# A change to a kernel

A Trainium2 kernel in raw Bass. Each change is traced through the code before it is run; then its result is given, and at the end why.

## The inputs

From the reference program:

~~~python
D_MODEL = 1024
BATCH = 1
SEQ = 128
DEPTH = 2
DEC_BATCH = 1
DEC_SEQ = 256
PAST_LEN = 128
GRID_W = 64
N_LAYERS_AB = (DEPTH + 1) // 2
N_LAYERS_C = DEPTH // 2
EPS = 1e-6
LRU_WIDTH = D_MODEL
LRU_BLOCKS = 8
LRU_C = 8.0
CONV_W = 4
CONV_PAD = (2, 1)
GDN_HEADS = 8
GDN_DK = 128
GDN_DV = 128
GDN_QKV = 2 * GDN_HEADS * GDN_DK + GDN_HEADS * GDN_DV
GDN_CHUNK = 64
GLA_HEADS = 4
GLA_DK = D_MODEL // 2 // GLA_HEADS
GLA_DV = D_MODEL // GLA_HEADS
GLA_RANK = 16
GLA_TAU = 16.0
GLA_CHUNK = 32
N_EXPERTS = 16
N_GROUPS = 4
TOP_K = 2
D_EXPERT = 512
AB_IN = 2 * LRU_WIDTH + GDN_QKV + GDN_HEADS * GDN_DV + 4 * GDN_HEADS
AB_MIX = LRU_WIDTH + GDN_HEADS * GDN_DV
C_IN = 2 * GLA_HEADS * GLA_DK + 2 * GLA_HEADS * GLA_DV + 2 * GLA_RANK
C_MIX = GLA_HEADS * GLA_DV
kernel_name = "hybrid_rglru_gdn_gla_moe_prefix_diffusion_step"
F32 = jnp.float32
~~~

The reference program's inputs, by name, type and shape:

~~~text
x_prompt: float32 [1, 128, 1024]
x_sample: float32 [1, 256, 1024]
state_lru: float32 [1, 1, 2, 1024]
state_gdn: float32 [1, 1, 2, 8, 128, 128]
state_gla: float32 [1, 1, 2, 4, 128, 256]
c: float32 [1, 1024]
c_ctx: float32 [1024]
ada_w: float32 [2, 1024, 6144]
ada_b: float32 [2, 6144]
norm1_g: float32 [2, 1024]
norm2_g: float32 [2, 1024]
final_norm_g: float32 [1024]
ab_w_in: float32 [1, 1024, 6176]
lru_conv_w: float32 [1, 4, 1024]
lru_conv_b: float32 [1, 1024]
lru_wa: float32 [1, 2, 8, 128, 128]
lru_ba: float32 [1, 2, 1024]
lru_wx: float32 [1, 2, 8, 128, 128]
lru_bx: float32 [1, 2, 1024]
lru_lam: float32 [1, 2, 1024]
gdn_conv_w: float32 [1, 4, 3072]
gdn_conv_b: float32 [1, 3072]
gdn_a_log: float32 [1, 2, 8]
gdn_dt_bias: float32 [1, 2, 8]
gdn_norm_g: float32 [1, 128]
ab_w_out: float32 [1, 2048, 1024]
gla_w_in: float32 [1, 1024, 3104]
gla_w2: float32 [1, 2, 16, 512]
gla_b2: float32 [1, 2, 512]
gla_norm_g: float32 [1, 256]
gla_w_out: float32 [1, 1024, 1024]
router_w: float32 [1024, 16]
router_b: float32 [16]
moe_w_gate: float32 [2, 16, 1024, 512]
moe_w_up: float32 [2, 16, 1024, 512]
moe_w_down: float32 [2, 16, 512, 1024]
~~~

## The kernel

This version passes the check below. Parts that the changes do not touch are left out, as marked.

~~~python
import concourse.bass as bass
from concourse import mybir
from contextlib import ExitStack
import numpy as np
P = 128
D = 1024
KD = D // P
T_PROMPT, T_SAMPLE = 128, 256
T = T_PROMPT + T_SAMPLE
NT = T // P
SEGS = ((0, 0, T_PROMPT), (1, T_PROMPT, T_SAMPLE))
GRID_W = 64
# ... lines 13 to 16 left out
DK = 128
E, DE = 16, 512
GLA_H, GLA_V = 4, 256
SUB = 32
SLOT = 2048
RING = 6
LEVELS = 7
CLAMP = 60.0
LRU_GATES = (4, 9, 14, 19)
LRU_FACTORS = tuple(b + 1 for b in LRU_GATES)
LRU_SCANS = tuple(b + 2 for b in LRU_GATES)
# ... lines 28 to 41 stand in the diff
        out[name] = (at, at + n)
        at += n
    return out, at
VC, NV = columns(_V)
CC, NCONST = columns(_C)
def constants():
    c = np.zeros((P, NCONST), np.float32)
    def put(name, a):
        c[:a.shape[0], CC[name][0]:CC[name][0] + a.shape[1]] = a
# ... lines 51 to 57 left out
    for d in range(2):
        for n in range(1, LEVELS):
            b = 2 ** n
            for col in range(64):
                first = (col // b) * 2 * b + (0 if d == 0 else b)
# ... lines 63 to 65 left out
    eh = np.zeros((P, H, 8))
    for h in range(H):
        eh[:, h, h] = eh[:, h, H + h] = 1.0
    put("ehead", eh.reshape(P, -1))
    put("sgn", np.repeat([1.0, -1.0], 64)[:, None])
    put("bwd", (np.arange(8) >= 4).astype(np.float32)[:, None])
# ... lines 72 to 77 stand in the diff
          ("moe1", 96)]
UNIT0, _n = {}, 0
for _name, _units in PHASES:
    UNIT0[_name] = _n
# ... lines 82 to 88 left out
def slot_bases():
    count, out = [0] * (2 * RING), {}
# ... lines 91 to 96 left out
BASE = slot_bases()
def build(nc, ws, vec, const, x_in, rw_in, tail_in, tail2_in, w2_in, lruw_in, s_gdn, s_gla, y_out, st_lru, st_gdn,
# ... lines 99 to 102 left out
    AX = mybir.AxisListType
    ctx = ExitStack()
    with ctx:
        def sb(name, shape):
            return ctx.enter_context(nc.sbuf_tensor(name, shape, F32))
        def sem(name):
            return ctx.enter_context(nc.semaphore(name))
        bank = [ctx.enter_context(nc.psum_tensor(f"bank{i}", [P, 512], F32)) for i in range(8)]
# ... lines 111 to 113 left out
        ring = sb("ring", [P, RING, SLOT])
        vecs = sb("vecs", [P, NV])
        cst = sb("cst", [P, NCONST])
# ... lines 117 to 126 stand in the diff
            return vecs[:, s + a:(e if b is None else s + b)]
        def cc(name, a=0, b=None, rows=P):
            s, e = CC[name]
            return cst[0:rows, s + a:(e if b is None else s + b)]
        ident, ones = cc("ident"), cc("ones").to_broadcast([P, P])
# ... lines 132 to 147 left out
        tk = carve(small)
# ... lines 149 to 162 left out
        tk = carve(work, WORK - 80)
        z1, z2, z3, z4 = tk(16), tk(16), tk(16), tk(16)
        sp = tk(16, 8, 2)
        slots = [ring[:, s, :] for s in range(RING)] + [work[:, s * SLOT:(s + 1) * SLOT] for s in range(RING)]
        normed, squares = mix[:, 0:KD, :], hT[:]
        tk = carve(work)
# ... lines 169 to 171 left out
        S = tk(2 * H * P, 2, H, P)
# ... lines 173 to 190 left out
        tk.at[0] = shared
# ... lines 192 to 199 left out
        tk.at[0] = shared
# ... lines 201 to 207 left out
        tk = carve(work, RING * SLOT)
        rt_s, rt_sel, rt_m, rt_a, rt_b, rt_o1, rt_o2, gates_ = (tk(48, 3, 16) for _ in range(8))
        rt_mx, rt_mn = tk(24, 12, 2), tk(24, 12, 2)
# ... lines 211 to 216 stand in the diff
        sg, hid, hidT = ([tk(DE) for _ in range(2)] for _ in range(3))
        assert tk.at[0] <= WORK, tk.at
        tk.at[0] = own
# ... lines 220 to 225 stand in the diff
        assert tk.at[0] <= WORK, tk.at
        htok = mix[:, KD:2 * KD, :].rearrange("p a b -> p (a b)").rearrange("p (t d) -> p t d", t=NT)
        accf = mix[:, 0:KD, :].rearrange("p a b -> p (a b)").rearrange("p (t d) -> p t d", t=NT)
        tk = carve(work)
# ... lines 230 to 327 left out
        gate_done = sem("gate_done")
        up_done = sem("up_done")
        sg_done = sem("sg_done")
        hid_done = sem("hid_done")
        htr_done = sem("htr_done")
        hidT_done = sem("hidT_done")
        down_done = sem("down_done")
# ... lines 335 to 361 left out
        routed = sem("routed")
        htok_read = sem("htok_read")
        x_scattered = sem("x_scattered")
        x_tok_loaded = [sem(f"x_tok{b}_loaded") for b in range(2)]
        y_tok_stored = [sem(f"y_tok{b}_stored") for b in range(2)]
        y_back = [sem(f"y_back{t}") for t in range(NT)]
        sel_done = sem("sel_done")
        x_turned = sem("x_turned")
        xg_read = sem("xg_read")
        p_y_read = sem("p_y_read")
        stored = sem("stored")
        loaded = [sem(f"slot{i}_loaded") for i in range(2 * RING)]
        free = [sem(f"slot{i}_free") for i in range(2 * RING)]
# ... lines 375 to 383 left out
        def bc3(a, n):
            return a.unsqueeze(2).to_broadcast([a.shape[0], a.shape[1], n])
        def bcm(a, n):
            return a.unsqueeze(1).to_broadcast([a.shape[0], n, a.shape[1]])
        @block.sync
        def _(sp):
# ... lines 390 to 392 left out
            def stream(phase, rounds, n_slots, step):
# ... lines 394 to 398 left out
                else:
                    for i in range(n_slots):
                        sp.wait_ge(free[i % RING], BASE[phase][i % RING] + 1 + i // RING)
                        sp.dma_start(slots[i % RING], ws[UNIT0[phase] + i]).then_inc(loaded[i % RING], 16)
# ... lines 403 to 405 left out
            with sp.Fori(0, HG) as g:
                def group_unit(i):
# ... lines 408 to 414 left out
                    sp.wait_ge(free[n], g * GROUP_USES[n] + (BASE["ab"][n] + 1 + i // RING))
                    sp.dma_start(slots[n], ws[unit]).then_inc(loaded[n], 16)
# ... lines 417 to 420 left out
                    sp.dma_start(st_gdn[g, d], S[:, d]).then_inc(state_saved, 16)
                sp.wait_ge(state_saved, g * 32 + 32)
# ... lines 423 to 433 stand in the diff
                for i in range(2 * RING):
                    if i == RING:
# ... lines 436 to 445 stand in the diff
            sp.dma_start(tw2, tail2_in).then_inc(tail_loaded, 16)
            sp.dma_start(w2sb, w2_in).then_inc(tail_loaded, 16)
            sp.dma_start(gS2, s_gla[0]).then_inc(gs_loaded, 16)
            with sp.Fori(0, 2) as r:
                for i in range(RING):
                    sp.wait_ge(free[i], r + (BASE["gla"][i] + 1))
                    sp.dma_start(slots[i], ws[r * RING + (UNIT0["gla"] + i)]).then_inc(loaded[i], 16)
# ... lines 453 to 456 left out
            sp.wait_ge(gs_loaded, 16 * (GLA_H + 1))
            sp.wait_ge(gs_saved, 16 * (GLA_H + 1))
            stream_experts(1)
# ... lines 460 to 466 stand in the diff
            mm, tr = pe.matmul, pe.transpose
            for i in range(2 * RING):
                pe.sem_inc(free[i], 1)
# ... lines 470 to 481 left out
            for i in range(ADA_FIRST):
                n = i % RING
                pe.wait_ge(loaded[n], 16 * (1 + i // RING))
                modulate(n, bank[i // 2][:, (i % 2) * 256:(i % 2) * 256 + 256], range(KD)).then_inc(free[n], 1)
# ... lines 486 to 501 left out
            with pe.Fori(0, HG) as g:
# ... lines 503 to 518 left out
                def to_tokens(j):
# ... lines 520 to 522 left out
                    src = kT[:, j, :] if j < 4 else vT[j % 2]
# ... lines 524 to 580 left out
                for stp in range(NT):
# ... lines 582 to 655 left out
                    for x, c, q, bk in both:
                        pe.wait_ge(v_read, g * 6 + (q0 + x + 1))
                        for h in range(H):
                            dst = bk[2][:, h * P:(h + 1) * P]
# ... lines 660 to 674 left out
            for m in range(KD):
                n = m % RING
                pe.wait_ge(loaded[n], 16 * (BASE["about"][n] + 1 + m // RING))
# ... lines 678 to 680 left out
                for k in range(2 * KD):
                    last = mm(bank[m % 2][:, 0:T], w[:, k, :], mix[:, k, :], start=(k == 0), stop=(k == 2 * KD - 1))
                    if k == 0 and m:
                        last.then_inc(free[(m - 1) % RING], 1)
                last.then_inc(out_done, 1)
            mean_square(1, free[(KD - 1) % RING])
            def experts(layer):
                pe.wait_ge(h_ready, 2 * layer + 2)
                for t in range(NT):
                    for k in range(KD):
                        last = mm(bank[7][:, t * E:(t + 1) * E], hT[:, k, t * P:(t + 1) * P], rw[:, k, :],
                                  start=(k == 0), stop=(k == KD - 1))
                last.then_inc(router_done, 1)
                for t in range(NT):
                    for half in range(2):
                        for j in range(4):
# ... lines 697 to 703 stand in the diff
                           start=(u == 0), stop=(u == t))
                for t in range(NT):
                    last = mm(bank[7][:, 64 + NT * E:64 + (NT + 1) * E], ones, rt_m[:, t, :], start=(t == 0),
# ... lines 707 to 713 stand in the diff
                with pe.If(full >= 1):
                    dense(layer)
            def picked(layer):
                phase = f"moe{layer}"
                def gather(e, bk):
                    pe.wait_ge(sel_done, e + 1 + 7 * layer)
                    for half in range(2):
                        for m in range(4):
                            for t in range(NT):
                                f = 4 * half + m
# ... lines 724 to 765 stand in the diff
                            last = mm(bank[5 + half][:], hidT1[:, j * P:(j + 1) * P],
                                      w[:, j % 2, half * 512:(half + 1) * 512], start=(j == 0), stop=(j == 3))
# ... lines 768 to 784 stand in the diff
                for t in range(NT):
                    pe.wait_ge(y_back[t], 32 * (layer + 1))
                    for half in range(2):
                        for j in range(4):
                            m = 4 * half + j
                            dst = bank[2 * t + half][:, j * P:(j + 1) * P]
# ... lines 791 to 795 left out
                for signal in (gate_done, up_done, htr_done):
                    pe.sem_inc(signal, 32)
                pe.sem_inc(down_done, 16)
            def dense(layer):
                phase = f"moe{layer}"
                with pe.Fori(0, E // 2) as ep:
                    def turn(n):
                        pe.wait_ge(hid_done, ep * 6 + (n + 1) + 48 * layer)
                        for j in range(DE // P):
                            last = tr(bank[4][:, j * P:(j + 1) * P], hid[n % 2][:, j * P:(j + 1) * P], ident)
                        last.then_inc(htr_done, 1)
                    def down(n):
                        so, t = n // 3 * RING, n % 3
# ... lines 809 to 821 left out
                    for n in range(6):
                        so, t = n // 3 * RING, n % 3
# ... lines 824 to 950 left out
        def _(act):
# ... lines 952 to 982 left out
            with act.Fori(0, HG) as g:
# ... lines 984 to 1061 left out
                for stp in range(NT):
# ... lines 1063 to 1074 left out
                    for x in range(2):
                        q, bk = quad[x], bank[3 * x:3 * x + 3]
                        act.wait_ge(n_tr, g * 6 + (q0 + x + 1))
                        A(q["L"].rearrange("p a b -> p (a b)"), bk[2][:], ACT.Copy).then_inc(l_done, 1)
                    for lv in range(LEVELS - 1):
                        for x in range(2):
                            q, bk = quad[x], bank[3 * x:3 * x + 3]
                            act.wait_ge(u_tr, g * 36 + (q0 * 6 + 2 * lv + x + 1))
                            A(q["Tm"].rearrange("p a b -> p (a b)"), bk[0][:], ACT.Copy).then_inc(t_done, 1)
                    for x in range(2):
                        q, bk = quad[x], bank[3 * x:3 * x + 3]
                        act.wait_ge(vnew_done, g * 6 + (q0 + x + 1))
                        A(q["L"].rearrange("p a b -> p (a b)"), bk[1][:], ACT.Copy).then_inc(v_read, 1)
# ... lines 1088 to 1094 left out
            def experts(layer):
                act.wait_ge(router_done, 3 * layer + 1)
                A(rt_s.rearrange("p a b -> p (a b)"), bank[7][:, 0:NT * E], ACT.Sigmoid).then_inc(router_sig, 1)
                act.wait_ge(router_done, 3 * layer + 2)
                for t in range(NT):
# ... lines 1100 to 1163 stand in the diff
                    def turned(n):
                        act.wait_ge(htr_done, ep * 6 + (n + 1) + 48 * layer)
                        A(hidT[n % 2], bank[4][:], ACT.Copy).then_inc(hidT_done, 1)
                    for n in range(6):
                        act.wait_ge(gate_done, ep * 6 + (n + 1) + 48 * layer)
                        A(sg[n % 2], bank[n % 2][:], ACT.Silu).then_inc(sg_done, 1)
# ... lines 1170 to 1172 left out
                act.wait_ge(hidT_done, 48 + 48 * layer)
            def gla():
                act.wait_ge(tail_done, 2)
                A(lrT, bank[7][:, 0:T], ACT.Copy).then_inc(glr_copied, 1)
# ... lines 1177 to 1228 left out
        def _(pool):
            TT = pool.tensor_tensor
            pool.wait_ge(rows_ready, 1)
            with pool.Fori(0, HG) as g:
                pool.wait_ge(group_start, g + 1)
                for j in range(8):
# ... lines 1235 to 1237 left out
                    src = qT[:, j, :] if j < 4 else kT[:, j - 4, :]
                    TT(sqb[j % 2], src, src, ALU.mult).then_inc(sq_pool, 1)
                pool.wait_ge(sq_pool, g * 8 + 8)
                pool.sem_inc(half_pool, 1)
                pool.wait_ge(cols_exp, g + 1)
                for stp in range(NT):
                    chunk = (stp, (0, 2, 1)[stp])
                    q0 = stp * 2
                    for x in range(2):
# ... lines 1247 to 1250 left out
                        TT(q["kdec"], kTok[:, c], bc3(ecols[:, 3, c, 4 * x:4 * x + 4], P), ALU.mult)
                        TT(q["vb"], vTok[:, c], bc3(ecols[:, 1, c, 4 * x:4 * x + 4], P), ALU.mult)
                        pool.wait_ge(exp_done, g * 6 + (q0 + x + 1))
                        TT(q["QK"], q["QK"], Qs[:, c], ALU.mult)
# ... lines 1255 to 1279 stand in the diff
            with pool.Fori(0, 2) as g:
                for hh in range(2):
# ... lines 1282 to 1296 left out
        def _(dve):
            V = nc.vector
            TT, TS, STT = V.tensor_tensor, V.tensor_scalar, V.scalar_tensor_tensor
# ... lines 1300 to 1323 left out
            def norm(n, permuted=False):
# ... lines 1325 to 1334 left out
                for k in range(KD):
                    for q, t0, tn in SEGS:
                        src, dst = normed[:, k, t0:t0 + tn], hT[:, k, t0:t0 + tn]
# ... lines 1338 to 1567 left out
            def route(layer):
# ... lines 1569 to 1591 left out
                for first, hot in ((True, rt_o1), (False, rt_o2)):
                    L(V.tensor_reduce(rt_k, rt_m, AX.X, ALU.max))
                    L(TT(rt_a, rt_m, bc3(rt_k, E), ALU.is_ge))
                    L(TT(rt_a, rt_a, bcm(cc("i16"), NT), ALU.mult))
                    L(V.tensor_reduce(rt_k, rt_a, AX.X, ALU.min))
                    L(TT(hot, bc3(rt_k, E), bcm(cc("i16"), NT), ALU.is_equal))
# ... lines 1598 to 1632 stand in the diff
                with dve.If(full >= 1):
                    dense(layer)
            def picked(layer):
                for e in range(2):
                    for t in range(NT):
                        last = TS(sel[e][:, t, :], places, rank[:, t, e:e + 1], None, ALU.is_equal)
                    last.then_inc(sel_done, 1)
                for k, hot in enumerate((rt_o1, rt_o2)):
                    TT(rt_b, gates_, hot, ALU.mult).then_inc(sel_done, 1)
                    dve.wait_ge(sel_done, 2 * k + 3 + 7 * layer)
                    V.tensor_reduce(rt_w[:, k, :], rt_b, AX.X, ALU.add).then_inc(sel_done, 1)
                    dve.wait_ge(sel_done, 2 * k + 4 + 7 * layer)
                for t in range(NT):
# ... lines 1646 to 1655 stand in the diff
                        for j in range(4):
                            m, q = 4 * half + j, min(t, 1)
                            xs = xT[:, m, t * P:(t + 1) * P]
                            last = STT(xs, bank[2 * t + half][:, j * P:(j + 1) * P], mod[layer][:, 40 + m, q:q + 1],
# ... lines 1660 to 1662 left out
                dve.sem_inc(hid_done, 32)
                dve.sem_inc(acc_done, 49)
            def dense(layer):
# ... lines 1666 to 1669 left out
                with dve.Fori(0, E // 2) as ep:
                    def add(n):
                        t = n % 3
                        dve.wait_ge(down_done, ep * 6 + (n + 1) + 48 * layer)
                        if t == 2:
                            dve.sem_inc(free[n // 3 * RING + 5], 1)
# ... lines 1676 to 1700 left out
            def gla():
# ... lines 1702 to 1711 left out
                for n in range(8):
                    for c in range(NT):
                        src, dst = gmin[:, n, c * P:(c + 1) * P], gabs[:, n, c * P:(c + 1) * P]
# ... lines 1715 to 1829 left out
    ws = np.concatenate([u for name, _ in PHASES for u in parts[name]])
# ... lines 1831 to 1834 left out
    def put(name, val):
        s, e = VC[name]
        vec[:val.shape[0], s:e] = val.reshape(val.shape[0], -1)
# ... lines 1838 to 1874 left out
    s_gla = np.zeros((GLA_H + 1, DK, 2, GLA_V), np.float32)
# ... lines 1876 to 1891 left out
~~~

## The check

Each version is built for the chip and then run in the instruction-level simulator with its race detector on. The run must end, and the outputs must be finite and agree with the reference within bounds. A version can fail by a data race, a semaphore race, a deadlock, NaN or inf, wrong values, a read of memory that it has not written, or a refusal by the build. The simulator fills memory that was never written with NaN and refuses most reads of bytes that still belong to an earlier tile.

## Change 1, to the kernel above

~~~diff
--- before.py
+++ after.py
@@ -28,14 +28,27 @@
 SUM_AT = tuple(range(6, 10)) + tuple(range(12, 16))
 SUM_LN = (11, 17)
 BIG = 1.0e30
-SMALL = 956 + 16 * 10 + 1024 + 16
-CAP = P
+SMALL = 956 + 16 * 5 + 1024 + 16
+CAP, NARROW = P, P // 2
+WIDE_AT = (0, 1, 3, 6, 9, 12)
+NARROW_AT = tuple(p for p in range(16) if p not in WIDE_AT)
+ORDER = WIDE_AT + NARROW_AT
+RANK_AT = tuple(ORDER.index(p) for p in range(16))
+ROW_AT = tuple(r * NARROW + min(r, len(WIDE_AT)) * (CAP - NARROW) for r in range(17))
+ROWS = ROW_AT[-1]
+BLANKS = ROWS * D // (P * 512)
+def narrow_banks():
+    out = {}
+    for p in NARROW_AT:
+        out[p] = 3 if out.get(p - 1) == 7 else 7
+    return out
+NARROW_BANK = narrow_banks()
 _V = [("c", 16), ("ada_b", 96), ("n1", 16), ("n2", 16), ("nf", 8), ("lcw", 32), ("lcb", 8), ("lba", 16),
       ("lbx", 16), ("lam", 16), ("gcw", 96), ("gcb", 24), ("gng", 1), ("h0", 16), ("glb", 8), ("glg", 2),
       ("rb", 16), ("arow", 1), ("trow", 1)]
 _C = [("ident", 128), ("ones", 1), ("neg_strict", 256), ("neg_incl", 256), ("pair", 256),
       ("lev", 768), ("fold", 2), ("ehead", 32), ("sgn", 1), ("bwd", 1), ("eps", 1), ("neg1", 1), ("i16", 16),
-      ("i4", 4)]
+      ("i4", 4), ("first", 16), ("place", 16)]
 def columns(table):
     at, out = 0, {}
     for name, n in table:
@@ -72,6 +85,8 @@
     put("eps", np.full((P, 1), EPS))
     put("neg1", np.full((P, 1), -1.0))
     put("i16", np.tile(np.arange(16.0) - 1024.0, (P, 1)))
+    put("first", np.tile(15.0 - np.arange(16.0) + np.array([65536.0, 32768.0] + [0.0] * 14), (P, 1)))
+    put("place", np.tile(np.array(ORDER) - 1024.0, (P, 1)))
     put("i4", np.tile(np.arange(4.0) - 1024.0, (P, 1)))
     return c
 PHASES = [("ada0", 24), ("ab", 48), ("about", 8), ("moe0", 96), ("gla", 12), ("glaout", 4),
@@ -117,10 +132,11 @@
         rw = sb("rw", [P, KD, E])
         small = sb("small", [P, SMALL])
         WORK = 24190
-        flag = ctx.enter_context(nc.sbuf_tensor("flag", [P, 10], mybir.dt.int32))
+        flag = ctx.enter_context(nc.sbuf_tensor("flag", [P, 10 + E], mybir.dt.int32))
         slot_ids = flag[:, 4:10]
-        x_slots = nc.dram_tensor("x_slots", [E * CAP, D], F32)[:, :]
-        y_slots = nc.dram_tensor("y_slots", [E * CAP, D], F32)[:, :]
+        expert_at = flag[:, 10:10 + E]
+        x_slots = nc.dram_tensor("x_slots", [ROWS, D], F32)[:, :]
+        y_slots = nc.dram_tensor("y_slots", [ROWS, D], F32)[:, :]
         work = sb("work", [P, WORK])
         def v(name, a=0, b=None):
             s, e = VC[name]
@@ -211,6 +227,7 @@
         rt_t, rt_u, rt_g, rt_h = (tk(12) for _ in range(4))
         rt_k = tk(3)
         slot_base, rt_w = tk(E), tk(2 * NT, 2, NT)
+        ex_key, ex_rank, ex_ids, ex_most, ex_cmp = tk(E), tk(E), tk(E), tk(1), tk(E * E, E, E)
         rank = tk(3 * (E + 1), NT, E + 1)
         upper, places = tk(P), tk(CAP)
         own = tk.at[0]
@@ -220,6 +237,7 @@
         sel = [tk(NT * CAP, NT, CAP) for _ in range(2)]
         gate_diag = tk(2 * NT * P, 2 * NT, P)
         xg = [tk(KD * CAP, KD, CAP) for _ in range(2)]
+        xg_narrow = [x[:, 0:4, :].rearrange("p j (h t) -> p j h t", h=2) for x in xg]
         x_tok = [tk(D) for _ in range(2)]
         y_tok = [tk(D) for _ in range(2)]
         sg1, hid1, hidT1 = tk(DE), tk(DE), tk(DE)
@@ -423,11 +441,10 @@
                 sp.dma_start(S, s_gdn[g]).then_inc(state_loaded, 16)
                 for i in range(23, GROUP):
                     group_unit(i)
-            zeros, blank = s_gla[GLA_H], x_slots[0:E * CAP].rearrange("(n p r) d -> n p (r d)", p=DK, r=8)
-            for n in range(E // 8):
-                for r in range(16):
-                    sp.dma_start(blank[n, :, r * 512:(r + 1) * 512], zeros.rearrange("p a b -> p (a b)"))\
-                        .then_inc(stored, 16)
+            zeros, blank = s_gla[GLA_H], x_slots.rearrange("(p r) d -> p (r d)", p=DK)
+            for r in range(BLANKS):
+                sp.dma_start(blank[:, r * 512:(r + 1) * 512], zeros.rearrange("p a b -> p (a b)"))\
+                    .then_inc(stored, 16)
             stream("about", 1, 8, 0)
             def stream_experts(layer):
                 phase = f"moe{layer}"
@@ -436,10 +453,14 @@
                         sp.wait_ge(x_ready, 2 * layer + 1)
                     sp.wait_ge(free[i], BASE[phase][i] + 1)
                     sp.dma_start(slots[i], ws[UNIT0[phase] + i]).then_inc(loaded[i], 16)
-                with sp.Fori(1, E // 2) as r:
-                    for i in range(2 * RING):
-                        sp.wait_ge(free[i], r + (BASE[phase][i] + 1))
-                        sp.dma_start(slots[i], ws[r * (2 * RING) + (UNIT0[phase] + i)]).then_inc(loaded[i], 16)
+                sp.wait_ge(routed, 4 * layer + 4)
+                for p in range(2, E):
+                    so = p % 2 * RING
+                    expert = sp.value_load(expert_at[0:1, RANK_AT[p]:RANK_AT[p] + 1], min_val=0, max_val=E - 1)
+                    for i in (0, 2, 1, 3, 4, 5):
+                        sp.wait_ge(free[so + i], p // 2 + (BASE[phase][so + i] + 1))
+                        sp.dma_start(slots[so + i], ws[expert * RING + (UNIT0[phase] + i)])\
+                            .then_inc(loaded[so + i], 16)
             sp.dma_start(st_lru, lru_st).then_inc(stored, 16)
             stream_experts(0)
             sp.wait_ge(x_ready, 2)
@@ -460,7 +481,7 @@
             for k in range(0, KD, 2):
                 sp.wait_ge(y_ready, k // 2 + 1)
                 sp.dma_start(y_out[:, k:k + 2, :], hT[:, k:k + 2, :]).then_inc(stored, 16)
-            sp.wait_ge(stored, 16 * (2 * E + 1) + 16 * (KD // 2))
+            sp.wait_ge(stored, 16 * (BLANKS + 1) + 16 * (KD // 2))
             sp.wait_ge(state_saved, 64)
         @block.tensor
         def _(pe):
@@ -697,7 +718,7 @@
                             last = tr(bank[2 * t + half][:, j * P:(j + 1) * P],
                                       hT[:, 4 * half + j, t * P:(t + 1) * P], ident)
                 last.then_inc(router_done, 1)
-                pe.wait_ge(routed, 3 * layer + 1)
+                pe.wait_ge(routed, 4 * layer + 1)
                 for t in range(NT):
                     for u in range(t + 1):
                         mm(bank[7][:, 64 + t * E:64 + (t + 1) * E], upper if u == t else ones, rt_m[:, u, :],
@@ -707,7 +728,7 @@
                               stop=(t == NT - 1))
                 last.then_inc(router_done, 1)
                 pe.wait_ge(htok_read, layer + 1)
-                pe.wait_ge(routed, 3 * layer + 2)
+                pe.wait_ge(routed, 4 * layer + 2)
                 full = pe.value_load(flag[0:1, 0:1])
                 with pe.If(full < 1):
                     picked(layer)
@@ -724,42 +745,53 @@
                                 last = mm(bk[half][:, m * CAP:(m + 1) * CAP], htok[:, t, f * P:(f + 1) * P],
                                           sel[e][:, t, :], start=(t == 0), stop=(t == NT - 1))
                         last.then_inc(x_turned, 1)
-                def project(n, ep, slot, out, done, slot_before):
+                def project_wide(p, kind, slot_behind):
+                    so = p % 2 * RING + 2 * kind
                     for k in range(KD):
-                        i = slot + k // 4
+                        i = so + k // 4
                         if k % 4 == 0:
-                            pe.wait_ge(loaded[i], ep * 16 + 16 * (BASE[phase][i] + 1))
+                            pe.wait_ge(loaded[i], p // 2 * 16 + 16 * (BASE[phase][i] + 1))
                         w = slots[i].rearrange("p (k f) -> p k f", k=4)
-                        last = mm(out[:], xg[n][:, k, :], w[:, k % 4, :], start=(k == 0), stop=(k == KD - 1))
-                        if k == 0 and slot_before is not None:
-                            last.then_inc(free[slot_before], 1)
+                        last = mm(bank[2 + kind][:], xg[p % 2][:, k, :], w[:, k % 4, :], start=(k == 0),
+                                  stop=(k == KD - 1))
+                        if k == 0 and slot_behind is not None:
+                            last.then_inc(free[slot_behind], 1)
                         if k == 3:
                             last.then_inc(free[i], 1)
-                    last.then_inc(done, 1)
-                def expert(ep, n, first=False, more_gate=True, more_x=True):
-                    so, nx = n * RING, (1 - n) * RING
-                    project(n, ep, so + 2, bank[3], up_done, so + 1 if first else nx + 5)
-                    if more_gate:
-                        pe.wait_ge(xg_read, ep * 4 + (2 * n + 4) + 32 * layer)
-                        pe.wait_ge(sg_done, ep * 2 + (n + 1) + 48 * layer)
-                        project(1 - n, ep + n, nx, bank[2], gate_done, so + 3)
-                    pe.wait_ge(hid_done, ep * 2 + (n + 1) + 48 * layer)
+                    last.then_inc((gate_done, up_done)[kind], 1)
+                def project_narrow(p, slot_behind):
+                    bk, x = bank[NARROW_BANK[p]], xg_narrow[p % 2]
+                    for k in range(KD):
+                        for kind in range(2):
+                            i = p % 2 * RING + 2 * kind + k // 4
+                            if k % 4 == 0:
+                                pe.wait_ge(loaded[i], p // 2 * 16 + 16 * (BASE[phase][i] + 1))
+                            w = slots[i].rearrange("p (k f) -> p k f", k=4)
+                            out = bk[NARROW:P] if kind == 0 else bk[0:NARROW]
+                            last = mm(out, x[:, k % 4, k // 4, :], w[:, k % 4, :], start=(k == 0), stop=(k == KD - 1))
+                            if k == 0 and kind == 0:
+                                last.then_inc(free[slot_behind], 1)
+                            if k == 3:
+                                last.then_inc(free[i], 1)
+                            if k == KD - 1:
+                                last.then_inc((gate_done, up_done)[kind], 1)
+                def turn_hidden(p, slots_behind):
+                    n = CAP if p in WIDE_AT else NARROW
+                    pe.wait_ge(hid_done, p + 1 + 48 * layer)
                     for j in range(DE // P):
-                        last = tr(bank[4][:, j * P:(j + 1) * P], hid1[:, j * P:(j + 1) * P], ident)
-                        if j == 0:
-                            last.then_inc(free[nx + 1 if more_gate else so + 3], 1)
+                        last = tr(bank[4][:, j * n:(j + 1) * n], hid1[0:n, j * P:(j + 1) * P], ident[0:n, 0:n])
+                        if j < len(slots_behind):
+                            last.then_inc(free[slots_behind[j]], 1)
                     last.then_inc(htr_done, 1)
-                    if more_x:
-                        pe.wait_ge(x_tok_loaded[n], ep * 16 + (16 + 112 * layer))
-                        for half in range(2):
-                            for j in range(4):
-                                last = tr(bank[half][:, j * P:(j + 1) * P],
-                                          x_tok[n][:, (4 * half + j) * P:(4 * half + j + 1) * P], ident)
-                            last.then_inc(x_turned, 1)
-                    for i in (4, 5):
-                        pe.wait_ge(loaded[so + i], ep * 16 + 16 * (BASE[phase][so + i] + 1))
-                    pe.wait_ge(hidT_done, ep * 2 + (n + 1) + 48 * layer)
-                    pe.wait_ge(p_y_read, ep * 4 + (2 * n + 1) + 33 * layer)
+                def turn_x(p):
+                    pe.wait_ge(x_tok_loaded[p % 2], (p // 2) * 32 + 224 * layer)
+                    for half in range(2 if p in WIDE_AT else 1):
+                        for j in range(4):
+                            last = tr(bank[half][:, j * P:(j + 1) * P],
+                                      x_tok[p % 2][:, (4 * half + j) * P:(4 * half + j + 1) * P], ident)
+                        last.then_inc(x_turned, 1 if p in WIDE_AT else 2)
+                def down_wide(p):
+                    so = p % 2 * RING
                     for half in range(2):
                         for j in range(DE // P):
                             w = slots[so + 4 + j // 2].rearrange("p (k d) -> p k d", k=2)
@@ -768,17 +800,48 @@
                             if half == 1 and j == 1:
                                 last.then_inc(free[so + 4], 1)
                         last.then_inc(down_done, 1)
+                def down_narrow(p):
+                    so = p % 2 * RING
+                    for j in range(DE // P):
+                        for half in range(2):
+                            w = slots[so + 4 + j // 2].rearrange("p (k d) -> p k d", k=2)
+                            last = mm(bank[5][half * NARROW:(half + 1) * NARROW], hidT1[:, j * NARROW:(j + 1) * NARROW],
+                                      w[:, j % 2, half * 512:(half + 1) * 512], start=(j == 0), stop=(j == 3))
+                            if half == 1 and j == 1:
+                                last.then_inc(free[so + 4], 1)
+                            if j == 3:
+                                last.then_inc(down_done, 1)
                 gather(0, bank[0:2])
                 gather(1, bank[5:7])
                 pe.wait_ge(xg_read, 2 + 32 * layer)
-                project(0, 0, 0, bank[2], gate_done, None)
-                expert(0, 0, first=True)
-                expert(0, 1)
-                with pe.Fori(1, E // 2 - 1) as ep:
-                    expert(ep, 0)
-                    expert(ep, 1)
-                expert(E // 2 - 1, 0, more_x=False)
-                expert(E // 2 - 1, 1, more_gate=False, more_x=False)
+                project_wide(0, 0, None)
+                for p in range(E):
+                    so, nx = p % 2 * RING, (p + 1) % 2 * RING
+                    behind = 1 if p == 0 else nx + 5
+                    if p in WIDE_AT:
+                        project_wide(p, 1, behind)
+                        behind = so + 3
+                    if p + 1 < E:
+                        pe.wait_ge(xg_read, 2 * p + 4 + 32 * layer)
+                        if p + 1 in WIDE_AT:
+                            pe.wait_ge(sg_done, p + 1 + 48 * layer)
+                            project_wide(p + 1, 0, behind)
+                            turn_hidden(p, (nx + 1,))
+                        else:
+                            project_narrow(p + 1, behind)
+                            turn_hidden(p, (nx + 1, nx + 3))
+                    else:
+                        turn_hidden(p, (behind,))
+                    if p + 2 < E:
+                        turn_x(p + 2)
+                    for i in (4, 5):
+                        pe.wait_ge(loaded[so + i], p // 2 * 16 + 16 * (BASE[phase][so + i] + 1))
+                    pe.wait_ge(hidT_done, p + 1 + 48 * layer)
+                    pe.wait_ge(p_y_read, 2 * p + 1 + 33 * layer)
+                    if p in WIDE_AT:
+                        down_wide(p)
+                    else:
+                        down_narrow(p)
                 pe.wait_ge(p_y_read, 2 * E + 1 + 33 * layer)
                 pe.sem_inc(free[RING + 5], 1)
                 pe.wait_ge(sel_done, 7 + 7 * layer)
@@ -1100,64 +1163,86 @@
                     for half in range(2):
                         last = A(htok[:, t, half * 512:(half + 1) * 512], bank[2 * t + half][:], ACT.Copy)
                 last.then_inc(htok_read, 1)
-                act.wait_ge(routed, 3 * layer + 2)
+                act.wait_ge(routed, 4 * layer + 2)
                 full = act.value_load(flag[0:1, 0:1])
                 with act.If(full < 1):
                     picked(layer)
                 with act.If(full >= 1):
                     dense(layer)
             def picked(layer):
-                def take_x(n, bk, count):
+                def take_x(p, bk):
+                    if p in WIDE_AT:
+                        for half in range(2):
+                            act.wait_ge(x_turned, 2 * p + half + 1 + 32 * layer)
+                            A(xg[p % 2][:, 4 * half:4 * half + 4, :].rearrange("p a b -> p (a b)"), bk[half][:],
+                              ACT.Copy).then_inc(xg_read, 1)
+                    else:
+                        act.wait_ge(x_turned, 2 * p + 2 + 32 * layer)
+                        A(xg[p % 2][:, 0:4, :].rearrange("p a b -> p (a b)"), bk[0][:], ACT.Copy)\
+                            .then_inc(xg_read, 2)
+                def load_x(p):
+                    n = p % 2
                     for half in range(2):
-                        act.wait_ge(x_turned, count + half + 32 * layer)
-                        A(xg[n][:, 4 * half:4 * half + 4, :].rearrange("p a b -> p (a b)"), bk[half][:], ACT.Copy)\
-                            .then_inc(xg_read, 1)
-                def load_x(n, e):
-                    act.dma_start(x_tok[n], x_rows[e]).then_inc(x_tok_loaded[n], 16)
-                def silu(count):
-                    act.wait_ge(gate_done, count + 48 * layer)
-                    A(sg1, bank[2][:], ACT.Silu).then_inc(sg_done, 1)
-                def expert(ep, n, more_gate=True, more_x=True, more_load=True):
-                    if more_gate:
-                        act.wait_ge(hid_done, ep * 2 + (n + 1) + 48 * layer)
-                        silu(ep * 2 + (n + 2))
-                    act.wait_ge(htr_done, ep * 2 + (n + 1) + 48 * layer)
-                    A(hidT1, bank[4][:], ACT.Copy).then_inc(hidT_done, 1)
-                    if more_x:
-                        take_x(n, bank[0:2], ep * 4 + (2 * n + 5))
-                    if more_load:
-                        load_x(n, ep * 2 + (n + 4))
-                    act.wait_ge(y_tok_stored[n], ep * 16 + (16 + 144 * layer))
+                        src = x_rows[RANK_AT[p]][:, half * 512:(half + 1) * 512]
+                        if p in WIDE_AT:
+                            act.dma_start(x_tok[n][:, half * 512:(half + 1) * 512], src).then_inc(x_tok_loaded[n], 16)
+                        else:
+                            act.dma_start(x_tok[n][half * NARROW:(half + 1) * NARROW, 0:512], src)\
+                                .then_inc(x_tok_loaded[n], 16)
+                def silu(p):
+                    act.wait_ge(gate_done, p + 1 + 48 * layer)
+                    if p in WIDE_AT:
+                        A(sg1, bank[2][:], ACT.Silu).then_inc(sg_done, 1)
+                    else:
+                        A(sg1[0:NARROW], bank[NARROW_BANK[p]][NARROW:P], ACT.Silu).then_inc(sg_done, 1)
+                def store_y(p):
+                    n = p % 2
+                    act.wait_ge(y_tok_stored[n], p // 2 * 32 + (32 + 288 * layer))
+                    if p in WIDE_AT:
+                        for half in range(2):
+                            act.wait_ge(down_done, 2 * p + half + 1 + 48 * layer)
+                            A(y_tok[n][:, half * 512:(half + 1) * 512], bank[5 + half][:], ACT.Copy)\
+                                .then_inc(p_y_read, 1)
+                    else:
+                        act.wait_ge(down_done, 2 * p + 2 + 48 * layer)
+                        A(y_tok[n][:, 0:512], bank[5][:], ACT.Copy).then_inc(p_y_read, 2)
+                    act.wait_ge(p_y_read, 2 * p + 3 + 33 * layer)
                     for half in range(2):
-                        act.wait_ge(down_done, ep * 4 + (2 * n + half + 1) + 48 * layer)
-                        A(y_tok[n][:, half * 512:(half + 1) * 512], bank[5 + half][:], ACT.Copy)\
-                            .then_inc(p_y_read, 1)
-                    act.wait_ge(p_y_read, ep * 4 + (2 * n + 3) + 33 * layer)
-                    act.dma_start(y_rows[ep * 2 + n], y_tok[n]).then_inc(y_tok_stored[n], 16)
-                x_rows = x_slots.rearrange("(e p) d -> e p d", p=CAP)
-                y_rows = y_slots.rearrange("(e p) d -> e p d", p=CAP)
+                        dst = y_rows[RANK_AT[p]][:, half * 512:(half + 1) * 512]
+                        if p in WIDE_AT:
+                            act.dma_start(dst, y_tok[n][:, half * 512:(half + 1) * 512]).then_inc(y_tok_stored[n], 16)
+                        else:
+                            act.dma_start(dst, y_tok[n][half * NARROW:(half + 1) * NARROW, 0:512])\
+                                .then_inc(y_tok_stored[n], 16)
+                x_rows = [x_slots[ROW_AT[r]:ROW_AT[r + 1]] for r in range(E)]
+                y_rows = [y_slots[ROW_AT[r]:ROW_AT[r + 1]] for r in range(E)]
                 act.sem_inc(p_y_read, 1)
                 for n in range(2):
-                    act.sem_inc(y_tok_stored[n], 16)
-                take_x(0, bank[0:2], 1)
-                take_x(1, bank[5:7], 3)
+                    act.sem_inc(y_tok_stored[n], 32)
+                take_x(0, bank[0:2])
+                take_x(1, bank[5:7])
                 act.wait_ge(x_scattered, 96 + 96 * layer)
-                for n in range(2):
-                    load_x(n, n + 2)
-                silu(1)
-                with act.Fori(0, E // 2 - 2) as ep:
-                    expert(ep, 0)
-                    expert(ep, 1)
-                for n in range(2):
-                    expert(E // 2 - 2, n, more_load=False)
-                expert(E // 2 - 1, 0, more_x=False, more_load=False)
-                expert(E // 2 - 1, 1, more_gate=False, more_x=False, more_load=False)
+                for p in range(2, 4):
+                    load_x(p)
+                silu(0)
+                for p in range(E):
+                    if p + 1 < E:
+                        act.wait_ge(hid_done, p + 1 + 48 * layer)
+                        silu(p + 1)
+                    act.wait_ge(htr_done, p + 1 + 48 * layer)
+                    n = 512 if p in WIDE_AT else 256
+                    A(hidT1[:, 0:n], bank[4][:, 0:n], ACT.Copy).then_inc(hidT_done, 1)
+                    if p + 2 < E:
+                        take_x(p + 2, bank[0:2])
+                    if p + 4 < E:
+                        load_x(p + 4)
+                    store_y(p)
                 act.sem_inc(sg_done, 32)
                 act.sem_inc(hidT_done, 32)
             def dense(layer):
                 for n in range(2):
-                    act.sem_inc(y_tok_stored[n], 144)
-                    act.sem_inc(x_tok_loaded[n], 112)
+                    act.sem_inc(y_tok_stored[n], 288)
+                    act.sem_inc(x_tok_loaded[n], 224)
                 act.sem_inc(xg_read, 32)
                 act.sem_inc(p_y_read, 33)
                 with act.Fori(0, E // 2) as ep:
@@ -1255,25 +1340,25 @@
                         TT(q["qe"], q["qe"], qT[:, :, c * P:(c + 1) * P], ALU.mult).then_inc(quad_pool, 1)
                 pool.wait_ge(quad_pool, g * 6 + 6)
             def place_tokens(layer):
-                pool.wait_ge(stored, 16 * (2 * E + 1))
+                pool.wait_ge(stored, 16 * (BLANKS + 1))
                 pool.wait_ge(htok_read, layer + 1)
-                pool.wait_ge(routed, 3 * layer + 3)
+                pool.wait_ge(routed, 4 * layer + 3)
                 for t in range(NT):
                     for k in range(2):
                         pool.indirect_dma_start(
                             x_slots, bass.IndirectOffsetOnAxis(ap=slot_ids[:, 2 * t + k:2 * t + k + 1], axis=0),
-                            htok[:, t, :], None, bounds_check=E * CAP - 1, oob_is_err=False)\
+                            htok[:, t, :], None, bounds_check=ROWS - 1, oob_is_err=False)\
                             .then_inc(x_scattered, 16)
             def fetch_results(layer):
                 pool.wait_ge(x_scattered, 96 + 96 * layer)
                 for b in range(2):
-                    pool.wait_ge(y_tok_stored[b], 144 * (layer + 1))
+                    pool.wait_ge(y_tok_stored[b], 288 * (layer + 1))
                 for t in range(NT):
                     for k, dst in enumerate((accf, htok)):
                         pool.indirect_dma_start(
                             dst[:, t, :], None, y_slots,
                             bass.IndirectOffsetOnAxis(ap=slot_ids[:, 2 * t + k:2 * t + k + 1], axis=0),
-                            bounds_check=E * CAP - 1, oob_is_err=False)\
+                            bounds_check=ROWS - 1, oob_is_err=False)\
                             .then_inc(y_back[t], 16)
             place_tokens(0)
             fetch_results(0)
@@ -1598,35 +1683,54 @@
                     if first:
                         L(STT(flat(rt_m), flat(hot), -2.0 * BIG, flat(rt_m), ALU.mult, ALU.add))
                 TT(rt_m, rt_o1, rt_o2, ALU.add).then_inc(routed, 1)
-                dve.wait_ge(routed, 3 * layer + 1)
+                dve.wait_ge(routed, 4 * layer + 1)
                 L(TT(rt_a, rt_m, rt_s, ALU.mult))
                 L(V.tensor_reduce(rt_k, rt_a, AX.X, ALU.add))
                 L(V.reciprocal(rt_k, rt_k))
                 L(TT(gates_, rt_a, bc3(rt_k, E), ALU.mult))
                 dve.wait_ge(router_done, 3 * layer + 3)
                 L(TT(rank[:, :, 0:E], bank[7][:, 64:64 + NT * E].rearrange("p (t e) -> p t e", t=NT), rt_m, ALU.mult))
-                L(V.tensor_reduce(rt_k[:, 0:1], bank[7][:, 64 + NT * E:64 + (NT + 1) * E], AX.X, ALU.max))
-                TS(flag[:, 0:1], rt_k[:, 0:1], CAP + 0.5, None, ALU.is_ge).then_inc(routed, 1)
-                dve.wait_ge(routed, 3 * layer + 2)
-                L(TS(rt_b, rank[:, :, 0:E], CAP + 0.5, float(E * CAP), ALU.is_ge, ALU.mult))
+                counts = bank[7][:, 64 + NT * E:64 + (NT + 1) * E]
+                L(STT(ex_key, counts, 16.0, cc("first"), ALU.mult, ALU.add))
+                L(TT(ex_cmp, bcm(ex_key, E), bc3(ex_key, E), ALU.is_gt))
+                L(V.tensor_reduce(ex_rank, ex_cmp, AX.X, ALU.add))
+                L(TS(ex_key, ex_rank, len(WIDE_AT) - 0.5, float(NARROW - CAP), ALU.is_le, ALU.mult))
+                L(TT(ex_key, counts, ex_key, ALU.add))
+                L(V.tensor_reduce(ex_most, ex_key, AX.X, ALU.max))
+                TS(flag[:, 0:1], ex_most, NARROW + 0.5, None, ALU.is_ge).then_inc(routed, 1)
+                L(TS(slot_base, ex_rank, float(CAP - NARROW), float((CAP - NARROW) * len(WIDE_AT)), ALU.mult, ALU.min))
+                L(STT(slot_base, ex_rank, float(NARROW), slot_base, ALU.mult, ALU.add))
+                dve.wait_ge(routed, 4 * layer + 2)
+                L(TS(rt_b, rank[:, :, 0:E], CAP + 0.5, float(ROWS), ALU.is_ge, ALU.mult))
                 L(TT(rt_a, rank[:, :, 0:E], rt_b, ALU.add))
                 L(TT(rt_a, rt_a, bcm(slot_base, NT), ALU.add))
                 for k, hot in enumerate((rt_o1, rt_o2)):
                     L(TT(rt_b, rt_a, hot, ALU.mult))
                     L(V.tensor_reduce(rt_k, rt_b, AX.X, ALU.add))
-                    last = V.tensor_copy(slot_ids[:, k::2], rt_k)
+                    last = TS(slot_ids[:, k::2], rt_k, -1.0, None, ALU.add)
                     if k == 0:
                         L(last)
                 last.then_inc(routed, 1)
-                dve.wait_ge(routed, 3 * layer + 3)
+                dve.wait_ge(routed, 4 * layer + 3)
+            def order_experts(layer):
+                i16 = cc("i16")
+                L = line
+                L(TT(ex_cmp, bcm(ex_rank, E), bc3(ex_ids, E), ALU.is_equal))
+                L(TT(ex_cmp, ex_cmp, bcm(i16, E), ALU.mult))
+                L(V.tensor_reduce(ex_key, ex_cmp, AX.X, ALU.min))
+                L(TT(ex_key, ex_key, cc("place"), ALU.subtract))
+                L(TS(ex_most, ex_most, NARROW + 0.5, None, ALU.is_lt))
+                L(STT(ex_key, ex_key, ex_most, cc("place"), ALU.mult, ALU.add))
+                TS(expert_at, ex_key, 1024.0, None, ALU.add).then_inc(routed, 1)
+                dve.wait_ge(routed, 4 * layer + 4)
             def experts(layer):
                 dve.wait_ge(h_ready, 2 * layer + 2)
+                TS(ex_ids, cc("i16"), 1024.0, None, ALU.add)
                 TS(upper, cc("neg_incl", 0, P), -1.0, None, ALU.is_ge)
                 V.memset(rank, 0.0)
-                TS(slot_base, cc("i16"), float(CAP), float(1024 * CAP - 1), ALU.mult, ALU.add)
                 line(V.tensor_tensor_scan(places, ones, ones, 0.0, ALU.mult, ALU.add))
                 route(layer)
-                dve.wait_ge(routed, 3 * layer + 2)
+                order_experts(layer)
                 full = dve.value_load(flag[0:1, 0:1])
                 with dve.If(full < 1):
                     picked(layer)
@@ -1646,10 +1750,16 @@
                     for k in range(2):
                         last = TS(gate_diag[:, 2 * t + k, :], ident, rt_w[:, k, t:t + 1], None, ALU.mult)
                 last.then_inc(sel_done, 1)
-                with dve.Fori(0, E) as e:
-                    dve.wait_ge(sg_done, e + 1 + 48 * layer)
-                    dve.wait_ge(up_done, e + 1 + 48 * layer)
-                    TT(hid1, bank[3][:], sg1, ALU.mult).then_inc(hid_done, 1)
+                for p in range(E):
+                    dve.wait_ge(sg_done, p + 1 + 48 * layer)
+                    dve.wait_ge(up_done, p + 1 + 48 * layer)
+                    if p and p not in WIDE_AT:
+                        dve.wait_ge(htr_done, p + 48 * layer)
+                    if p in WIDE_AT:
+                        TT(hid1, bank[3][:], sg1, ALU.mult).then_inc(hid_done, 1)
+                    else:
+                        TT(hid1[0:NARROW], bank[NARROW_BANK[p]][0:NARROW], sg1[0:NARROW], ALU.mult)\
+                            .then_inc(hid_done, 1)
                 for t in range(NT):
                     for half in range(2):
                         dve.wait_ge(acc_tr, 2 * t + half + 1 + 6 * layer)
~~~

### Trace

1. Hunks in order.
 - Constants: SMALL loses 80 floats. CAP/NARROW, WIDE_AT, ROW_AT, ROWS, BLANKS and NARROW_BANK appear; `_C` gains "first" and "place".
 - `flag` grows by 16 int32 (`expert_at`); `x_slots` and `y_slots` shrink to ROWS.
 - Work carve: ex_* buffers and the `xg_narrow` view.
 - sync: 22 blanking DMAs; weights fetched by a loaded expert number; new `stored` totals.
 - tensor: unrolled expert loop, wide and narrow projections.
 - scalar: unrolled loop, split x and y DMAs, x_tok_loaded and y_tok_stored doubled.
 - gpsimd: new bounds and counts.
 - vector: ranking, slot bases, `order_experts`, fourth `routed` step, unrolled hidden product.

2. Sizes. ROWS = 16·64 + 6·64 = 1408. BLANKS = 1408·1024/65536 = 22. The view `(p r) d` has r = 11, or 11264 floats = 22·512, so every row is zeroed. `stored` reaches 16·(22+1) with the `st_lru` store, as `place_tokens` asks; the final sync wait adds 16·(KD // 2).

3. Does SMALL still hold its carve? Its lines are left out. However, `z1..z4` and `sp` are 5·16 floats carved at `WORK - 80`, which matches the 5·16 removed from SMALL. The rest cannot be summed. SBUF change: cst +128 bytes, flag +64, small −320, so the total falls.

4. Work: 12288 + 384 + 48 + 48 + 3 + 16 + 6 + 305 + 51 + 256 = 13405 = `own`. The picked buffers add 768 + 768 + 2048 + 2048 + 2048 + 1536 = 9216, giving 22621, below 24190.

5. Ranking. Key = 16·count + 15 − i, with bonuses 65536 and 32768 for experts 0 and 1; all keys are distinct and exact in fp32. `ex_cmp[j,i]` = key[i] > key[j], and its sum over i is the rank of j. Experts 0 and 1 get ranks 0 and 1, matching the prefetched weights for positions 0 and 1 and `sel[0]`, `sel[1]`. Each op has at most one PSUM input (`counts`).
 The full flag compares count − 64·wide with 64.5. slot_base = 64·rank + min(64·rank, 384), which equals ROW_AT. The old base held a −1; now `TS(slot_ids..., -1.0` does it.

6. `order_experts`: row r takes the minimum of (rank[i] == r)·(i − 1024), so expert − 1024. On the full path it falls to ORDER − 1024, and position p reads `expert_at[RANK_AT[p]]` = p, the dense order. The unit index expert·6 + i equals the old r·12 + so + i. Values are correct on both paths.

7. `routed`: DVE increments it four times per layer. PE and ACT wait for 2, Pool for 3, sync for 4, all offset by 4·layer. Can layer 1 overwrite `expert_at` before sync has read it? Each `value_load` precedes its weight DMA, whose `loaded` PE awaits before the results that lead to layer 1. Closed by that chain.

8. Slot frees, by hand.
 - Before the loop: frees 0. p=0: up frees 1 and 2; the gate of 1 frees 3 and 6; `turn_hidden(0,(7,))` frees 7; down frees 4.
 - p=1: up frees 5 and 8; `project_narrow(2, 9)` frees 9, 0, 2; `turn_hidden(1,(1,3))` frees 1 and 3.
 - p=2 narrow: `behind` = 11, freed by the gate of 3.
 - p=15: `behind` = 5 is freed by the transposes, and the final `sem_inc(free[RING + 5])` gives 11.
 Each slot is freed once per expert, on the matmul that is its last use or on a later TensorE instruction; the Trainium skill (TensorE: Matmul & The Clock Gate) states that matmuls complete in program order, and the final `sem_inc` stands behind the `p_y_read` wait.

9. Can sync's order 0,2,1,3,4,5 hang? With p and p+1 narrow, slot nx+5 is freed at the k=0 gate matmul of p+1. That needs only slot nx+0 loaded, which sync issues before nx+5. All four projection slots precede it too. No cycle.

10. Narrow banks: 2→7, 4→7, 5→3, 7→7, 8→3, 10→7, 11→3, 13→7, 14→3, 15→7. Expert 5 writes bank 3 in iteration 4; expert 3's reader finished before `hid_done` 4, awaited in iteration 3. Expert 15 writes bank 7 in iteration 14; expert 13's readers finished before `hid_done` 14, awaited in iteration 13. Wide expert 6's up reaches bank 3 after `hid_done` 6. The first use of bank 7 follows `routed` 2, after DVE's last count read. Bank 2 is guarded by `sg_done`.

11. Two accumulation groups share a bank in `project_narrow` and `down_narrow`. They occupy partitions 0-63 and 64-127, separate quadrants. By the Trainium skill's PSUM page, `first_mm` clears only written quadrants, so neither group loses its sum.
 ACT may start Silu on 64-127 at `gate_done` while the last up matmul writes 0-63. The same page says different quadrants of one bank do not collide. This holds if the detector uses quadrants.

12. Narrow layout: x_tok partition 64h+t, column j·128+f, holds feature 512h+128j+f. After transposing, `x[:, k % 4, k // 4, :]` is feature block k. Output half h lands at partitions 64h+t and is stored to columns 512h. Correct. Every x_tok cell read was loaded, and all 1408 y rows are stored.
 `ident[0:n,0:n]` gives a K=64 transpose to a [128,64] output. Silu reads from partition 64 and writes from 0, with both starts on quadrants.

13. Single buffers. sg1: ACT waits `hid_done` p+1 before writing p+1. hid1: narrow `up_done` now comes before the transposes of p−1, so is hid1 overwritten? `dve.wait_ge(htr_done, p + 48 * layer)` closes it; for wide p, up is queued after those transposes. hidT1 and bank 4: transposes of p follow down of p−1, and `hidT_done` was awaited.

14. Counts. x_tok_loaded: 32 per expert, p=2 waits 32, p=14 waits 224, seven experts per parity. The next load on a parity follows `take_x` of the previous, so no early fill meets a wait. y_tok_stored: 32 + 8·32 = 288; p=2 waits 64. p_y_read: 1 + 32 = 33. x_turned and xg_read: 2 each, 32. down_done: 32 + 16 = 48. The dense increments match.

15. Banks 0 and 1: `turn_x(p+2)` follows `xg_read` 2p+4, so expert p+1 has been copied out. xg[p%2] is rewritten only after the projections of p. ACT's iteration p needs only PE's work through iteration p in the same order, so there is no cycle at p=0, 7 or 15.

16. Remaining doubt: sync makes 14 unrolled `value_load`s per layer, and whether registers suffice rests on the builder. On the full path, narrow ranks above 64 scatter into neighbouring rows; ranks above 128 or past 1407 are skipped.

17. No fault was found. The riskiest new access is DVE's narrow write of hid1, closed by the `htr_done` wait; next is Silu beside the up matmul, closed by separate quadrants. Forecast: a pass, with register use and bank-level checking as residual risks.

Verdict before the run: it passes the check (chance of passing: 77 in 100).

### Result

The version passed the check. It also gave the right result on a Trainium2 chip.

## Why change 1 passed

A near version failed with a data race:

~~~text
RaceCondition: Single-core race (core 0)
WRITE(work) without proper synchronization with prior op READ(work) which is PE instruction #2578, but this WRITE is only synchronized with PE instructions through #2577.
Prior Instruction I-4470 :  PE Matmult wait:S[hid_done]>=2 out=[dt.float32@bank4_set:[[512, 128], [1, 128]]] in=[dt.float32@cst_set:[[1755, 128], [1, 128]], dt.float32@work_set+21596:[[24190, 128], [1, 128]]] start_tensor_calc=True stop_tensor_calc=True is_transpose=True tile_size=(128, 128) tile_position=(0, 0)  update:S[slot1_free]++1
[cut]
~~~

From that version to this one:

~~~diff
--- before.py
+++ after.py
@@ -35,4 +35,7 @@
 ORDER = WIDE_AT + NARROW_AT
 RANK_AT = tuple(ORDER.index(p) for p in range(16))
+ROW_AT = tuple(r * NARROW + min(r, len(WIDE_AT)) * (CAP - NARROW) for r in range(17))
+ROWS = ROW_AT[-1]
+BLANKS = ROWS * D // (P * 512)
 def narrow_banks():
     out = {}
@@ -133,6 +136,6 @@
         slot_ids = flag[:, 4:10]
         expert_at = flag[:, 10:10 + E]
-        x_slots = nc.dram_tensor("x_slots", [E * CAP, D], F32)[:, :]
-        y_slots = nc.dram_tensor("y_slots", [E * CAP, D], F32)[:, :]
+        x_slots = nc.dram_tensor("x_slots", [ROWS, D], F32)[:, :]
+        y_slots = nc.dram_tensor("y_slots", [ROWS, D], F32)[:, :]
         work = sb("work", [P, WORK])
         def v(name, a=0, b=None):
@@ -225,5 +228,5 @@
         rt_k = tk(3)
         slot_base, rt_w = tk(E), tk(2 * NT, 2, NT)
-        ex_key, ex_rank, ex_ids, ex_cmp = tk(E), tk(E), tk(E), tk(E * E, E, E)
+        ex_key, ex_rank, ex_ids, ex_most, ex_cmp = tk(E), tk(E), tk(E), tk(1), tk(E * E, E, E)
         rank = tk(3 * (E + 1), NT, E + 1)
         upper, places = tk(P), tk(CAP)
@@ -439,9 +442,8 @@
                 for i in range(23, GROUP):
                     group_unit(i)
-            zeros, blank = s_gla[GLA_H], x_slots[0:E * CAP].rearrange("(n p r) d -> n p (r d)", p=DK, r=8)
-            for n in range(E // 8):
-                for r in range(16):
-                    sp.dma_start(blank[n, :, r * 512:(r + 1) * 512], zeros.rearrange("p a b -> p (a b)"))\
-                        .then_inc(stored, 16)
+            zeros, blank = s_gla[GLA_H], x_slots.rearrange("(p r) d -> p (r d)", p=DK)
+            for r in range(BLANKS):
+                sp.dma_start(blank[:, r * 512:(r + 1) * 512], zeros.rearrange("p a b -> p (a b)"))\
+                    .then_inc(stored, 16)
             stream("about", 1, 8, 0)
             def stream_experts(layer):
@@ -480,5 +482,5 @@
                 sp.wait_ge(y_ready, k // 2 + 1)
                 sp.dma_start(y_out[:, k:k + 2, :], hT[:, k:k + 2, :]).then_inc(stored, 16)
-            sp.wait_ge(stored, 16 * (2 * E + 1) + 16 * (KD // 2))
+            sp.wait_ge(stored, 16 * (BLANKS + 1) + 16 * (KD // 2))
             sp.wait_ge(state_saved, 64)
         @block.tensor
@@ -1186,5 +1188,5 @@
                             act.dma_start(x_tok[n][:, half * 512:(half + 1) * 512], src).then_inc(x_tok_loaded[n], 16)
                         else:
-                            act.dma_start(x_tok[n][half * NARROW:(half + 1) * NARROW, 0:512], src[0:NARROW])\
+                            act.dma_start(x_tok[n][half * NARROW:(half + 1) * NARROW, 0:512], src)\
                                 .then_inc(x_tok_loaded[n], 16)
                 def silu(p):
@@ -1211,8 +1213,8 @@
                             act.dma_start(dst, y_tok[n][:, half * 512:(half + 1) * 512]).then_inc(y_tok_stored[n], 16)
                         else:
-                            act.dma_start(dst[0:NARROW], y_tok[n][half * NARROW:(half + 1) * NARROW, 0:512])\
+                            act.dma_start(dst, y_tok[n][half * NARROW:(half + 1) * NARROW, 0:512])\
                                 .then_inc(y_tok_stored[n], 16)
-                x_rows = x_slots.rearrange("(e p) d -> e p d", p=CAP)
-                y_rows = y_slots.rearrange("(e p) d -> e p d", p=CAP)
+                x_rows = [x_slots[ROW_AT[r]:ROW_AT[r + 1]] for r in range(E)]
+                y_rows = [y_slots[ROW_AT[r]:ROW_AT[r + 1]] for r in range(E)]
                 act.sem_inc(p_y_read, 1)
                 for n in range(2):
@@ -1339,5 +1341,5 @@
                 pool.wait_ge(quad_pool, g * 6 + 6)
             def place_tokens(layer):
-                pool.wait_ge(stored, 16 * (2 * E + 1))
+                pool.wait_ge(stored, 16 * (BLANKS + 1))
                 pool.wait_ge(htok_read, layer + 1)
                 pool.wait_ge(routed, 4 * layer + 3)
@@ -1346,5 +1348,5 @@
                         pool.indirect_dma_start(
                             x_slots, bass.IndirectOffsetOnAxis(ap=slot_ids[:, 2 * t + k:2 * t + k + 1], axis=0),
-                            htok[:, t, :], None, bounds_check=E * CAP - 1, oob_is_err=False)\
+                            htok[:, t, :], None, bounds_check=ROWS - 1, oob_is_err=False)\
                             .then_inc(x_scattered, 16)
             def fetch_results(layer):
@@ -1357,5 +1359,5 @@
                             dst[:, t, :], None, y_slots,
                             bass.IndirectOffsetOnAxis(ap=slot_ids[:, 2 * t + k:2 * t + k + 1], axis=0),
-                            bounds_check=E * CAP - 1, oob_is_err=False)\
+                            bounds_check=ROWS - 1, oob_is_err=False)\
                             .then_inc(y_back[t], 16)
             place_tokens(0)
@@ -1695,9 +1697,10 @@
                 L(TS(ex_key, ex_rank, len(WIDE_AT) - 0.5, float(NARROW - CAP), ALU.is_le, ALU.mult))
                 L(TT(ex_key, counts, ex_key, ALU.add))
-                L(V.tensor_reduce(rt_k[:, 0:1], ex_key, AX.X, ALU.max))
-                TS(flag[:, 0:1], rt_k[:, 0:1], NARROW + 0.5, None, ALU.is_ge).then_inc(routed, 1)
-                L(TS(slot_base, ex_rank, float(CAP), -1.0, ALU.mult, ALU.add))
+                L(V.tensor_reduce(ex_most, ex_key, AX.X, ALU.max))
+                TS(flag[:, 0:1], ex_most, NARROW + 0.5, None, ALU.is_ge).then_inc(routed, 1)
+                L(TS(slot_base, ex_rank, float(CAP - NARROW), float((CAP - NARROW) * len(WIDE_AT)), ALU.mult, ALU.min))
+                L(STT(slot_base, ex_rank, float(NARROW), slot_base, ALU.mult, ALU.add))
                 dve.wait_ge(routed, 4 * layer + 2)
-                L(TS(rt_b, rank[:, :, 0:E], CAP + 0.5, float(E * CAP), ALU.is_ge, ALU.mult))
+                L(TS(rt_b, rank[:, :, 0:E], CAP + 0.5, float(ROWS), ALU.is_ge, ALU.mult))
                 L(TT(rt_a, rank[:, :, 0:E], rt_b, ALU.add))
                 L(TT(rt_a, rt_a, bcm(slot_base, NT), ALU.add))
@@ -1705,5 +1708,5 @@
                     L(TT(rt_b, rt_a, hot, ALU.mult))
                     L(V.tensor_reduce(rt_k, rt_b, AX.X, ALU.add))
-                    last = V.tensor_copy(slot_ids[:, k::2], rt_k)
+                    last = TS(slot_ids[:, k::2], rt_k, -1.0, None, ALU.add)
                     if k == 0:
                         L(last)
@@ -1717,6 +1720,6 @@
                 L(V.tensor_reduce(ex_key, ex_cmp, AX.X, ALU.min))
                 L(TT(ex_key, ex_key, cc("place"), ALU.subtract))
-                L(TS(rt_k[:, 1:2], rt_k[:, 0:1], NARROW + 0.5, None, ALU.is_lt))
-                L(STT(ex_key, ex_key, rt_k[:, 1:2], cc("place"), ALU.mult, ALU.add))
+                L(TS(ex_most, ex_most, NARROW + 0.5, None, ALU.is_lt))
+                L(STT(ex_key, ex_key, ex_most, cc("place"), ALU.mult, ALU.add))
                 TS(expert_at, ex_key, 1024.0, None, ALU.add).then_inc(routed, 1)
                 dve.wait_ge(routed, 4 * layer + 4)
@@ -1751,4 +1754,6 @@
                     dve.wait_ge(sg_done, p + 1 + 48 * layer)
                     dve.wait_ge(up_done, p + 1 + 48 * layer)
+                    if p and p not in WIDE_AT:
+                        dve.wait_ge(htr_done, p + 48 * layer)
                     if p in WIDE_AT:
                         TT(hid1, bank[3][:], sg1, ALU.mult).then_inc(hid_done, 1)
~~~

The place most easily broken is `hid1`, a single buffer. For a narrow position, `project_narrow(p + 1, behind)` is issued before `turn_hidden`, and it produces gate and up together. So DVE can see both `sg_done` and `up_done` for p+1 while the transposes of `hid1` for p are still unfinished. The line that orders them is `dve.wait_ge(htr_done, p + 48 * layer)`: `htr_done` is incremented by the last transpose of the preceding position.

The near version lacked that line. Its message shows a WRITE(work) against a PE transpose that waits `S[hid_done]>=2`, writes bank4 and updates `slot1_free`. That is the first transpose of `turn_hidden(1, (nx + 1, nx + 3))`, reading `hid1`. The message does not print the writer; it is likely the narrow product for p=2, synchronized only through the PE instruction just before. The rule comes from the message: a write must be synchronized with PE instructions through the prior reader, and order on the reader's queue behind an earlier matmul does not give that.

Wide positions need no such wait: `project_wide(p, 1, behind)` is queued after the transposes of p−1, and the Trainium skill's TensorE page says matmuls complete in program order, so `up_done` covers them. The other differences (ROWS, `ex_most`) do not touch this pair.

The trace in hindsight. Step 13 decided it: it asked whether `hid1` is overwritten early and closed on the `htr_done` wait, with the right reason for wide positions. Step 3 rested partly on left-out lines (the SMALL carve) and step 16 on the builder's registers; the pass settles both. Step 11's quadrant reading is settled for the simulator by the pass and is consistent with the chip giving the right result. Step 16's full path with overflowing narrow ranks is not shown to have run.

To carry over. When a projection is moved ahead of the transposes that read a single hidden buffer, check that the buffer's next writer waits for something that shows them complete, such as the transposes' own semaphore or that of a matmul queued after them, since the projection's completion no longer covers them.
